# A change to a kernel

A Trainium2 kernel in raw Bass. Each change is traced through the code before it is run; then its result is given, and at the end why.

## The inputs

From the reference program:

~~~python
D_MODEL = 1024
BATCH = 1
SEQ = 512
DEPTH = 2
N_A = DEPTH // 2
N_B = DEPTH - N_A
DIFF_HEADS = 8
DIFF_HEAD_DIM = 64
DIFF_V_DIM = 2 * DIFF_HEAD_DIM
DIFF_QK_WIDTH = DIFF_HEADS * 2 * DIFF_HEAD_DIM
DIFF_V_WIDTH = DIFF_HEADS * DIFF_V_DIM
MLA_HEADS = 8
MLA_NOPE = 128
MLA_ROPE = 64
MLA_V = 128
Q_LORA = 384
KV_LORA = 256
D_FF = 4 * D_MODEL
ROPE_THETA = 10000.0
EPS = 1e-6
SUBLN_EPS = 1e-5
Q_BLOCK = 128
DEPTH_2 = 1
HEAD_DIM = 64
MIX_WIDTH = D_MODEL
GROUP_WIDTH = MIX_WIDTH // 4
CONV_WIDTH = 3
POOL_WINDOWS = (2, 4, 8, 16)
POOL_GROUP = GROUP_WIDTH // len(POOL_WINDOWS)
DSA_HEADS = GROUP_WIDTH // HEAD_DIM
IDX_HEADS = 8
IDX_DIM = 64
DSA_TOPK_MAX = 256
MOBA_HEADS = GROUP_WIDTH // HEAD_DIM
MOBA_BLOCK = 256
MOBA_TOPB_MAX = 3
REL_BUCKETS = 32
REL_MAX_DIST = 128
N_ATTN_HEADS = DSA_HEADS + MOBA_HEADS
D_FF_2 = -(-8 * D_MODEL // (3 * 256)) * 256
PLE_DIM = 256
MOBA_Q_BLOCK = 64
RMS_EPS = 1e-6
IN_COLS = sum(SPLIT_SIZES)
_drawn_inputs = setup_inputs
def setup_inputs(seed=0):
    out = dict(first_inputs(seed))
    for name, value in second_inputs(seed + 1).items():
        if name != "x":
            out[name + "_2"] = value
    return out
def setup_inputs(seed=0):
    import zlib
    import numpy as np
    out = dict(_drawn_inputs(seed))
    spreads = {}
    factors = {'lambda_q2': 8.0,
     'kv_in_norm_g': 7.063,
     'kv_norm_g': 7.062,
     'q_norm_g': 8.0,
     'pool_scale_2': 2.68,
     'g_ple_2': 23.573}
    for name, (base, spread) in spreads.items():
        noise = np.random.default_rng([zlib.crc32(name.encode()), seed]).standard_normal(out[name].shape)
        drawn = base * np.exp(spread * noise) if base else spread * noise
        out[name] = __import__('jax').numpy.asarray(drawn.astype(out[name].dtype))
    for name, factor in factors.items():
        out[name] = (out[name] * factor).astype(out[name].dtype)
    return out
~~~

## The kernel

This version passes the check below. Parts that the changes do not touch are left out, as marked.

~~~python
from contextlib import ExitStack
import numpy as np
import concourse.bass as bass
from concourse import mybir
F32 = mybir.dt.float32
F32R = mybir.dt.float32r
BF16 = mybir.dt.bfloat16
ALU = mybir.AluOpType
ACT = mybir.ActivationFunctionType
AX = mybir.AxisListType
P = 128
S = 512
QT = S // P
D = 1024
KD = D // P
# ... lines 16 to 18 left out
ROUNDS = FF // D
# ... lines 20 to 27 left out
    at = 0
# ... lines 29 to 38 left out
          ("w_in", 4, 7), ("w_in2", 5, 38), ("att2", 4, 38),
          ("w_out", 4, 8), ("proj0", 1, 4), ("gu0", 8, 16), ("dn0", 4, 8), ("gu1", 8, 16), ("dn1", 4, 8),
          ("gu2", 6, 12), ("dn2", 4, 8), ("proj1", 1, 4), ("ple", 4, 8), ("end2", 0, 0))
C, T = {}, {}
def _plan():
    c = t = 0
    for name, n_chunks, n_tiles in STAGES:
        C[name], T[name] = c, t
        c, t = c + n_chunks, t + n_tiles
    return c, t
N_CHUNKS, N_TILES = _plan()
SQUARED = (8, 8, 8, 2, 3, 8, 16, 0, 8, 8, 8, 8)
ADDED = (4, 7, 7, 1, 2, 7, 14, 0, 7, 3, 7, 3)
N_NORMS = len(SQUARED)
# ... lines 53 to 58 stand in the diff
SWAP = QKV_STEPS[CHUNK_BANKS[5:].index(0)] - 6
def head_chunk(n):
    return 6 + n if 6 + n in QKV_STEPS else None
def is_rope(c):
    return c is not None and c % 3 != 2
def score_banks(n):
    return 0 if n <= SWAP else 2
IDX_HEADS, TOPK = 8, 128
IDX_SCALE = IDX_HEADS ** -0.5 * 64 ** -0.5
HEAD_SCALE = 64 ** -0.5
ROUNDS_TOP = TOPK // 8
TAKEN = -3e38
IDX_OFF = [0, 0, 2 * P, 5 * P]
BUCKETS, MAX_DIST = 32, 128
# ... lines 73 to 80 left out
FIRST, SECOND = slice(0, KD // 2 * 256), slice(KD // 2 * 256, KD * 256)
HALVES = (slice(0, S // 2), slice(S // 2, S))
RES_DVE, RES_POOL = (0, 3, 5, 7), (1, 2, 4, 6)
# ... lines 84 to 89 left out
    pair, par = jb // 2, jb % 2
# ... lines 91 to 95 left out
DONE_AT = {t: T["w_in2"] + 37 + n for n, t in enumerate((T_JOB[0][2], T_JOB[1][2], T_DV[0], T_JOB[0][3], T_JOB[1][3], T_DV[1]))}
# ... lines 97 to 114 left out
def build(nc, wst, xT, gains, cos, sin, ident_in, mask_in, lam, pT_in, tab_in, buckets_in, pool_w_in, pool_fix_in, outT):
    ctx = ExitStack()
    with ctx:
        def sem(name):
            return ctx.enter_context(nc.semaphore(name))
        base = [(nc.sbuf_base + 31) // 32 * 32]
        top = nc.sbuf_usable_end
        def at(name, shape, dt, offset):
            return nc.alloc_sbuf_tensor_at(name, shape, dt, offset=offset)
        def sb(name, shape, dt=F32):
            n = (2 if dt == BF16 else 4) * int(np.prod(shape[1:]))
            t = at(name, shape, dt, base[0])
            base[0] += (n + 31) // 32 * 32
            assert base[0] <= top, (name, base[0], top)
            return t
        h = sb("h", [P, KD, S])
        raw = [sb(f"raw{s}", [P, CHUNK]) for s in range(2)]
        whi = [sb(f"whi{s}", [P, CHUNK], F32R) for s in range(2)]
        wlo = [sb(f"wlo{s}", [P, CHUNK], F32R) for s in range(2)]
        xa_at = base[0]
        xa_hi, xa_lo = sb("xa_hi", [P, KD, S], F32R), sb("xa_lo", [P, KD, S], F32R)
        xb_at = base[0]
        xb = sb("xb", [P, KD, 2, S], F32R)
        xb_hi, xb_lo = xb[:, :, 0, :], xb[:, :, 1, :]
        cos_t, sin_t = sb("cos_t", [P, S]), sb("sin_t", [P, S])
        rstd_at = base[0]
        rstd_f = sb("rstd_f", [P, S])
        sq_at = base[0]
        sq_tmp, ssq = sb("sq_tmp", [P, S]), sb("ssq", [P, S])
        gain = sb("gain", [P, N_GAINS])
        ident = sb("ident", [P, P])
# ... lines 146 to 151 stand in the diff
        iw = sb("iw", [P, QT, IDX_HEADS])
        top8 = sb("top8", [P, 8])
        pool_fix = sb("pool_fix", [P, 2, PAD])
        g_x2 = sb("g_x2", [P, KD])
        half_neg = sb("half_neg", [P, QT])
        lam_ab = sb("lam_ab", [P, 4])
        neg_lam = sb("neg_lam", [P, 1])
        gsub = sb("gsub", [P, 1])
        negmin = sb("negmin", [P, 2, 8])
        rowsum, rinv = sb("rowsum", [P, 2, 8]), sb("rinv", [P, 2, QT])
        coef2, eps_o = sb("coef2", [P, 2, QT]), sb("eps_o", [P, HEADS, QT])
        o_ss, o_ms, o_rstd = (sb(n, [P, QT]) for n in ("o_ss", "o_ms", "o_rstd"))
        G = base[0]
        K = 1024
        qk_raw = [at(f"qk_raw{j}", [P, 2, 2, S], F32, xb_at + (16 + 8 * j) * K) for j in range(2)]
        v_tok = at("v_tok", [P, QT, D], F32, G)
# ... lines 168 to 171 left out
        cos_r, sin_r = (at(n, [P, S], F32, G + (58 + 2 * j) * K) for j, n in enumerate(("cos_r", "sin_r")))
# ... lines 173 to 187 left out
        cq2, ck2 = (at(n, [P, 2, S], F32, G + (20 + 4 * j) * K) for j, n in enumerate(("cq2", "ck2")))
        cv = at("cv", [P, QT, 256], F32, G + 28 * K)
        dq2, dk2 = (at(n, [P, 2, S], F32, G + (32 + 4 * j) * K) for j, n in enumerate(("dq2", "dk2")))
        dv = at("dv", [P, QT, 256], F32, G + 40 * K)
        nbias = at("nbias", [P, HEADS, 2 * P], F32, G + 44 * K)
        conv_in, conv_gate, conv_y = (at(n, [P, 2, S], F32, G + (52 + 4 * j) * K)
                                      for j, n in enumerate(("conv_in", "conv_gate", "conv_y")))
# ... lines 195 to 202 left out
        probs2 = [at(f"probs2{s}", [P, ROWLEN], F32, G + o * K) for s, o in enumerate((0, 5, 59, 10))]
        pT_pair = at("pT_pair", [P, 2 * ROWLEN // P, P], F32, xa_at + 6 * K)
        pool_w = at("pool_w", [P, 2, P], F32, xa_at + 31 * K)
        gate_t, silu_t, up_t, hid_t = (at(n, [P, 2, S], F32, G + 4 * K * j)
                                       for j, n in enumerate(("gate_t", "silu_t", "up_t", "hid_t")))
# ... lines 208 to 210 left out
        p_hi, p_lo = (at(n, [P, 2, S], F32R, G + (24 + 4 * j) * K) for j, n in enumerate(("p_hi", "p_lo")))
# ... lines 212 to 221 left out
        v_tok2 = at("v_tok2", [P, QT, D], F32, G)
        qr_eo = at("qr_eo", [P, 4, S], F32, G + 16 * K)
        k_eo = at("k_eo", [P, 2, S], F32, G + 24 * K)
        rope_tmp2 = at("rope_tmp2", [P, 2, S], F32, G + 28 * K)
        table2 = at("table2", [P, 2, S], F32, G + 32 * K)
        mla_qn = [at(f"mla_qn{s}", [P, S], F32, G + 28 * K + 2 * K * s) for s in range(2)]
        mla_qr = [at(f"mla_qr{s}", [P, S], F32R, G + 32 * K + 2 * K * s) for s in range(2)]
        mla_kr = at("mla_kr", [P, S], F32R, G + 36 * K)
        mla_kr_lo = at("mla_kr_lo", [P, S], F32R, xa_at + 30 * K)
        k_eo_hi = at("k_eo_hi", [P, 2, S], F32R, xa_at + 4 * K)
        k_eo_lo = at("k_eo_lo", [P, 2, S], F32R, xa_at + 8 * K)
        mla_v = [at(f"mla_v{s}", [P, QT, P], F32, G + 24 * K + 2 * K * s) for s in range(2)]
        qr_hi = [at(f"qr_hi{j}", [P, S], F32R, xa_at + o * K) for j, o in enumerate((24, 26, 12, 28))]
        qr_lo = at("qr_lo", [P, 4, S], F32R, G + 16 * K)
        ckv = at("ckv", [P, 2, S], F32, G + 36 * K)
        ckv_hi, ckv_lo = (at(n, [P, 2, S], F32R, G + 40 * K + 4 * K * j) for j, n in enumerate(("ckv_hi", "ckv_lo")))
        cq_raw = at("cq_raw", [P, 3, S], F32, G + 48 * K)
# ... lines 239 to 244 stand in the diff
        ps = [ctx.enter_context(nc.psum_tensor(f"ps{b}", [P, S], F32)) for b in range(8)]
        STAT, BC, PT0, O_PS, OT = ps[6], ps[7], 4, ps[6], ps[7]
        MLA_O = PAIR_O = (ps[6], ps[7])
        PT, PT_LAST = ([ps[b0 + b][:, col:col + P * (i + 1)] for i, (b, col) in enumerate(((0, 0), (1, 0), (0, P), (1, 0)))]
                       for b0 in (PT0, 2))
        raw_full = [sem(f"raw_full{s}") for s in range(2)]
        whi_done = sem("whi_done")
        wlo_done = sem("wlo_done")
        tile_done = sem("tile_done")
        bank_free = [sem(f"bank_free{b}") for b in range(4)]
        first_full = [sem(f"first_full{j}") for j in range(3)]
        second_full = sem("second_full")
        first_hi = sem("first_hi")
        first_lo = sem("first_lo")
# ... lines 259 to 263 left out
        x_loaded = [sem(f"x_loaded{i}") for i in range(4)]
        x_next = sem("x_next")
        const_loaded = sem("const_loaded")
        gain_loaded = sem("gain_loaded")
        buckets_loaded = sem("buckets_loaded")
        dve_const = sem("dve_const")
        xh_done = sem("xh_done")
        xl_done = sem("xl_done")
        hid_hi = sem("hid_hi")
        hid_sq = sem("hid_sq")
        hid_lo = sem("hid_lo")
        sq_done = sem("sq_done")
        ssq_done = sem("ssq_done")
        stat_done = sem("stat_done")
        ms_done = sem("ms_done")
# ... lines 279 to 284 stand in the diff
        kr_zero = sem("kr_zero")
        lam_exp = sem("lam_exp")
        score_done = sem("score_done")
        score_free = [sem(f"score_free{c}") for c in range(2)]
        rope_hi = sem("rope_hi")
        stage_full = [sem(f"stage_full{s}") for s in range(2)]
        mla_full = [sem(f"mla_full{s}") for s in range(2)]
        v_full = [sem(f"v_full{s}") for s in range(2)]
        rope_lo = sem("rope_lo")
        kr_full = sem("kr_full")
        mask_done = sem("mask_done")
        mask_row_done = sem("mask_row_done")
        nm_done = sem("nm_done")
        ri_done = sem("ri_done")
        rc_done = sem("rc_done")
# ... lines 300 to 353 left out
        consts = [(ident[:, :], ident_in), (cos_t[:, :], cos), (sin_t[:, :], sin),
# ... lines 355 to 359 left out
        def _(sp):
# ... lines 361 to 364 left out
            def load_pairs(c0, c1):
                with sp.Fori(0, (c1 - c0) // 2) as i:
# ... lines 367 to 396 left out
            for dst, src in consts:
                sp.dma_start(dst, src).then_inc(const_loaded, 16)
# ... lines 399 to 454 left out
            for j, half in enumerate(HALVES):
# ... lines 456 to 459 left out
        def _(pe):
            def products(out, lhs_hi, lhs_lo, rhs_hi, rhs_lo, first, last):
                pe.matmul(out, lhs_hi, rhs_hi, start=first, stop=False)
# ... lines 463 to 515 left out
            def features_two(c, t0, xhi, xlo, fresh, norm, n0):
                parts = [[w[(c + j) % 2][:, :].rearrange("p (k m) -> p k m", k=KD) for w in (whi, wlo)] for j in range(2)]
                def by_high(j, k, part, start=False):
                    for a in range(2):
                        pe.matmul(ps[(t0 + 2 * j + a) % 4][:, :], parts[j][part][:, k, a * P:(a + 1) * P], xhi[:, k, :],
# ... lines 521 to 544 left out
                for j, (w_hi, _) in enumerate(parts):
                    for k in range(KD):
                        if j == 0:
                            pe.wait_ge(fresh[1], fresh[2] + k + 1)
                        elif k == 3:
                            stat(norm)
                        elif k == 6:
                            broadcast(norm)
# ... lines 553 to 561 left out
                for u in parts:
                    if 0 in halves:
                        bank_ready(t0 + u, per, i)
                    for half in halves:
                        q = slice((2 * u + half) * P, (2 * u + half + 1) * P)
                        out = ps[(t0 + u) % 4][:, half * 256:half * 256 + 256]
                        for k in range(KD):
                            mm = products(out, xhi[:, k, q], xlo[:, k, q], w_hi[:, k, :], w_lo[:, k, :],
                                          k == 0, k == KD - 1)
                    if 1 in halves:
                        mm.then_inc(tile_done, 1)
            def stat(n):
                pe.wait_ge(ssq_done, SSQ[n + 1])
                for q in range(QT):
# ... lines 576 to 581 stand in the diff
                for q in range(QT):
                    mm = pe.matmul(BC[:, q * P:(q + 1) * P], src[:, q:q + 1].to_broadcast([P, P]), ident[:, :],
                                   start=True, stop=True)
                mm.then_inc(bc_done, 1)
            def late_rstd(norm, k):
                if k == 3:
                    stat(norm)
                elif k == (4 if norm == 0 else 6):
                    if norm == 0:
                        pe.wait_ge(const_loaded, 16 * len(consts))
                    broadcast(norm)
            def linear(stage, pairs, xhi, xlo, fresh, norm=None, hook=None):
                c, t = C[stage], T[stage]
                features(c % 2, c, t, xhi, xlo, fresh=fresh, hook=hook)
                features((c + 1) % 2, c + 1, t + 2, xhi, xlo,
                         hook=(lambda k: late_rstd(norm, k)) if norm is not None else None)
                with pe.Fori(1, pairs) as i:
# ... lines 599 to 604 left out
            def mlp(stage, norm, xhi, xlo, hhi, hlo, x0, hid0, rows=False):
                c, t = C[stage], T[stage]
                def one_round(r, first):
                    for u in range(4):
                        hook = None
                        if first and u == 1:
                            hook = lambda k: broadcast(norm) if k == 4 else None
                        elif first and u == 2 and rows:
                            bias_by_distance()
                        features((c + u) % 2, c + u + 8 * r, t + 2 * u, xhi, xlo, per=16, i=r, hook=hook,
                                 fresh=(xh_done, xl_done, x0) if first and u == 0 else None)
                        if first and u == 0:
                            stat(norm)
# ... lines 618 to 621 left out
                with pe.Fori(1, ROUNDS) as r:
                    one_round(r, False)
            pe.wait_ge(zeros_done, 1)
            for _ in range(WARM):
                pe.matmul(BC[:, 0:P], zeros[:, :], zeros[:, :], start=True, stop=True)
# ... lines 627 to 672 left out
            def transposes(src, ready, n, part=range(QT), turned=False, into=PT):
                for j in part:
# ... lines 675 to 680 left out
                    for kt in range(i + 1):
                        at_kt = i - kt if turned else kt
                        mm = pe.transpose(into[i][:, at_kt * P:(at_kt + 1) * P],
                                          src[:, OFF[i] + kt * P:OFF[i] + (kt + 1) * P], ident[:, :])
                    mm.then_inc(tr_done, 1)
            def weighted(src, vals, head, n, taken):
                if not (isinstance(n, int) and n < 1):
                    pe.wait_ge(taken, n)
                for j, i in enumerate(TR_ORDER):
# ... lines 690 to 694 left out
            def turn(src, n, x_before):
# ... lines 696 to 698 left out
                for i in range(QT):
                    mm = pe.transpose(OT[:, i * P:(i + 1) * P], src[:, i, :], ident[:, :])
                mm.then_inc(ot_done, 1)
            def diff_transposes(n, part=range(QT)):
                transposes(probs[n % 2][:, 0, :], lambda j, i: (a_done, 4 * n + j + 1), n, part,
# ... lines 704 to 748 left out
            def out_last():
                k = KD - 1
                pe.wait_ge(xh_done, X["diff_o"] + KD)
                for part in (0, 1):
                    if part:
                        pe.wait_ge(xl_done, X["diff_o"] + KD)
                    for u in range(2):
                        w_hi, w_lo = (w[(C["wo_a"] + u) % 2][:, :].rearrange("p (k m) -> p k m", k=KD)[:, k, :] for w in (whi, wlo))
                        for a in range(2):
                            out, m = ps[WO_BANKS[2 * u + a]][:, :], slice(a * P, a * P + P)
                            if part:
# ... lines 760 to 851 left out
            def mla_step(par, n, scores=True):
                ready = lambda j, i: (pn_done, 4 * n + j + 1)
                if scores:
                    first = isinstance(n, int) and n == 0
                    mla_scores(1 - par, n + 1, (0, 1))
                    if first:
                        mla_scores(1 - par, n + 1, (2,))
                    transposes(mla_probs[par], ready, HEADS + n, (0, 1, 2))
                    if not first:
# ... lines 861 to 870 left out
            with pe.Fori(0, HEADS // 2 - 1) as i:
# ... lines 872 to 880 left out
            for q in range(QT):
                for j, sums in enumerate((ssq, sq_tmp)):
# ... lines 883 to 897 left out
            for q in range(QT):
                mm = pe.transpose(STAT[:, IDX_HEADS * q:IDX_HEADS * (q + 1)], ik_iw[64:64 + IDX_HEADS, q * P:(q + 1) * P],
                                  ident[64:64 + IDX_HEADS, 64:64 + IDX_HEADS])
# ... lines 901 to 935 left out
            def weighted2(pair):
# ... lines 937 to 942 left out
                for kt in range(QT):
                    for jb in (2 * pair, 2 * pair + 1):
                        _, _, v, hd = JOBS[jb]
                        half, first = slice(64 * (jb % 2), 64 * (jb % 2) + 64), pair_keys(jb, kt)
                        mm = pe.matmul(PAIR_O[pair % 2][half, P * kt:S], v[:, kt, 64 * hd:64 * hd + 64],
                                       pT_pair[:, first:first + QT - kt, :].rearrange("p k q -> p (k q)"), start=(kt == 0), stop=(kt == QT - 1))
# ... lines 949 to 991 left out
            def proj(u):
                c, t = C[f"proj{u}"], T[f"proj{u}"]
                norm = 8 + 2 * u
                at = {(0, 1): stat, (2, 0): broadcast} if u == 0 else {(1, 1): stat, (2, 1): broadcast}
                for a in range(4):
                    if u == 0 and a == 1:
                        continue
                    features(c % 2, c, t + a, p_hi, p_lo, kt=2, cols=512, n=2 if u == 0 and a == 0 else 1, a_from=a,
                             hook=lambda k: at[a, k](norm) if (a, k) in at else None)
# ... lines 1001 to 1003 left out
            def gate_up(r, n, first):
                c, t = C[f"gu{r}"], T[f"gu{r}"]
                if first:
# ... lines 1007 to 1009 left out
                with pe.Fori(2 if first else 0, n // 2) as i:
# ... lines 1011 to 1022 left out
            for r, n in enumerate(GU_TILES):
# ... lines 1024 to 1032 left out
            for j, half in enumerate(HALVES):
# ... lines 1034 to 1039 left out
        def _(act):
            def hi(c0, j, t_before):
                slot = c0 % 2
                act.wait_ge(raw_full[slot], 16 * (c0 // 2 + 1) + 8 * j)
                if not isinstance(t_before, int) or t_before > 0:
                    act.wait_ge(tile_done, t_before)
                act.activation(whi[slot][:, :], raw[slot][:, :], ACT.Copy).then_inc(whi_done, 1)
            def bank_out(t, per=0, i=0):
                act.wait_ge(bank_free[t % 4], t // 4 + 1 + (per // 4) * i)
            def x_hi(dst, src, scale):
                act.activation(dst, src, ACT.Copy, scale=scale).then_inc(xh_done, 1)
# ... lines 1051 to 1077 left out
            def take_v(c, u):
                b = CHUNK_BANKS[c] + u
                act.wait_ge(tile_done, 2 * c + u + 1)
                for half in range(2):
                    q = 2 * u + half
                    ins = act.activation(v_tok[:, q, 256 * (c // 3):256 * (c // 3) + 256],
                                         ps[b][:, 256 * half:256 * half + 256], ACT.Copy, scale=rstd_t[:, q:q + 1])
                ins.then_inc(bank_free[b], 1)
            hi(2, 0, 2)
            hi(3, 0, 4)
            act.wait_ge(rstd_t_done, 1)
            for u in range(2):
                take_v(2, u)
            hi(4, 0, 6)
            hi(5, 0, 8)
# ... lines 1093 to 1102 left out
            def copy_pT(pT, par, n, part=range(QT), src=PT):
                for j in part:
# ... lines 1105 to 1120 left out
            def head_hi(dst, n, n0, scale):
                act.wait_ge(ot_done, n0 + n + 1)
                act.activation(dst[:, n, :], OT[:, :], ACT.Copy, scale=scale).then_inc(xh_done, 1)
            def diff_step(n):
# ... lines 1125 to 1127 left out
                if c is not None:
                    hi(c + 1, 0, 2 * c)
                elif n == HEADS - 2:
                    hi(C["wo_a"] + 1, 0, T["wo_a"])
# ... lines 1132 to 1168 left out
            def residual(stage, dst, gname, ahead=False):
                c, t = C[stage], T[stage]
                for u in range(4):
                    if u >= 3 * ahead:
                        hi(c + u + 1, 0, t + 2 * u)
                    if ahead and u == 1:
                        hi(c + 3, 0, t + 4)
                    for a in range(2):
                        bank_out(t + 2 * u + a)
                        x_hi(dst[:, 2 * u + a, :], h[:, 2 * u + a, :], gname(2 * u + a))
            def mlp(stage, hhi, dst, gname, rows=False):
                c, t = C[stage], T[stage]
                def one_round(r, first, last):
                    for u in range(4):
                        if not (first and u == 1):
                            hi(c + u + 1, 8 * r, t + 2 * u + 16 * r)
                        if first and u == 0:
                            hi(c + 2, 0, t + 2)
                        if first and u == 2 and rows:
# ... lines 1188 to 1190 left out
                            act.dma_start(rows_view, bias_rows[0:HEADS, :].unsqueeze(1).to_broadcast([HEADS, P, ROWS]))\
# ... lines 1192 to 1195 left out
                    for d in range(4):
                        hi(c + d + 5, 8 * r, t + 8 + 2 * d + 16 * r)
                        if last:
                            for a in range(2):
                                k = 2 * d + a
                                bank_out(t + 8 + k, 16, r)
                                x_hi(dst[:, k, :], h[:, k, :], gname(k))
# ... lines 1203 to 1207 left out
                with act.Fori(1, ROUNDS - 1) as r:
# ... lines 1209 to 1213 left out
            hi(c + 1, 0, t)
            for k in range(KD):
                x_hi(xb_hi[:, k, :], h[:, k, :], g("attn1", k))
            hi(c + 2, 0, t + 2)
# ... lines 1218 to 1220 left out
            hi(c + 3, 0, t + 4)
            act.wait_ge(rope_done, 9)
            act.activation(k_eo_hi[0:32, :, :], k_eo[0:32, :, :], ACT.Copy).then_inc(rope_hi, 1)
            hi(c + 4, 0, t + 6)
# ... lines 1225 to 1228 left out
            hi(c + 1, 0, t)
            hi(c + 2, 0, t + 8)
            act.wait_ge(rstd_t_done, 4)
            for q in range(QT):
                for half in range(2):
                    tt = t + 8 + 2 * q + half
                    act.wait_ge(tile_done, tt + 1)
                    act.activation(v_tok2[:, q, 512 * half:512 * half + 512], ps[tt % 4][:, :], ACT.Copy,
                                   scale=rstd_t[:, 12 + q:13 + q]).then_inc(bank_free[tt % 4], 1)
            c, t = C["uq"], T["uq"]
            for u in range(3):
                hi(c + u + 1, 0, t + 4 * u)
# ... lines 1241 to 1253 left out
            def mla_copy_pT(par, n):
                for j, i in enumerate(TR_ORDER):
# ... lines 1256 to 1272 left out
            with act.Fori(0, HEADS // 2 - 1) as i:
# ... lines 1274 to 1280 left out
            for u in range(4):
                hi(c + u + 1, 0, t + (0, 2, 4, 5)[u])
# ... lines 1283 to 1290 left out
            def take_tokens(dst, tiles, first=0):
                for u, tt in enumerate(tiles, first):
                    act.wait_ge(tile_done, DONE_AT.get(tt, tt + 1))
                    for half in range(2):
                        q = 2 * u + half
                        ins = act.activation(dst[:, q, :], ps[tt % 4][:, 256 * half:256 * half + 256], ACT.Copy,
# ... lines 1297 to 1310 left out
            def copy_pT2(jb):
                n = 2 * HEADS + jb
                for j, i in enumerate(TR_ORDER):
# ... lines 1314 to 1332 left out
            hi(c + 1, 0, T["w_in2"])
            index_relu(2)
            hi(c + 2, 0, T_CK + 2)
            take_tokens(cv, (T_CV, T_CV + 1))
            index_relu(3)
            hi(c + 3, 0, T_CV + 2)
            hi(c + 4, 0, T_DQ + 2)
            exp2(0, (0, 1))
            hi(c + 5, 0, T_DK + 2)
# ... lines 1342 to 1347 left out
            for jb in range(8):
# ... lines 1349 to 1355 left out
                if jb % 2 == 0:
                    hi(c + jb // 2 + 1, 0, T_PROJ[jb - 1] + 1 if jb else DONE_AT[T_DV[1]])
# ... lines 1358 to 1364 left out
            def take_copy(dst, tt, square=None):
# ... lines 1366 to 1368 left out
                act.activation(dst, ps[tt % 4][:, :], ACT.Copy).then_inc(bank_free[tt % 4], 1)
            c, t = C["w_out"], T["w_out"]
            for u in range(4):
                hi(c + u + 1, 0, t + 2 * u)
# ... lines 1373 to 1381 left out
            def half_high(c, half, t_before):
                act.wait_ge(raw_full[c % 2], 16 * (c // 2 + 1))
                act.wait_ge(tile_done, t_before)
                part, made = ((FIRST, half_hi), (SECOND, whi_done))[half]
                act.activation(whi[c % 2][:, part], raw[c % 2][:, part], ACT.Copy).then_inc(made, 1)
            def onto_residual(gname, n0, stage):
                def part(k):
                    done, order = (res_dve, RES_DVE) if k in RES_DVE else (res_pool, RES_POOL)
                    act.wait_ge(done, len(order) * n0 + order.index(k) + 1)
# ... lines 1391 to 1394 left out
                hi(C[f"proj{n0}"] + 1, 0, T[f"proj{n0}"])
                proj(n0, (0, 1, 2))
                part(0)
                proj(n0, (3,))
                part(1)
                second_hi(0)
                for k in range(2, 6):
                    part(k)
                second_hi(1)
                for k in range(6, KD):
                    part(k)
                for k in range(KD):
                    square(k)
            onto_residual("ffn_pre", 0, "gu0")
            def take_raw(t0):
                for a in range(2):
                    act.wait_ge(tile_done, t0 + a + 1)
                    act.activation(raw_tiles[:, a, :], ps[(t0 + a) % 4][:, :], ACT.Copy).then_inc(bank_free[(t0 + a) % 4], 1)
            def take_rstd(n):
                act.wait_ge(bc_done, n + 1)
# ... lines 1415 to 1423 stand in the diff
                            take_raw(t)
                            half_high(c + 2, 1, t + 2)
                            take_rstd(9)
                        if first and s == 0:
                            act.wait_ge(raw_scaled, 2)
# ... lines 1429 to 1438 stand in the diff
                for u in range(4):
                    hi(c + u + 1, 0, t + 2 * u)
                    for a in range(2):
                        if r == 0:
                            take_copy(branch[:, 2 * u + a, :], t + 2 * u + a)
                        elif r == len(GU_TILES) - 1:
                            bank_out(t + 2 * u + a)
                            act.activation(squares2[:, 2 * u + a, :], branch[:, 2 * u + a, :], ACT.Square).then_inc(sq_done, 1)
            for r, n in enumerate(GU_TILES):
                gate_up(r, n)
                down(r)
            onto_residual("ple", 1, "ple")
            c, t = C["ple"], T["ple"]
            half_high(c + 2, 0, t + 2)
# ... lines 1453 to 1455 left out
            for u in range(4):
                if u == 1:
                    hi(c + 3, 0, t + 4)
# ... lines 1459 to 1469 left out
            for j, half in enumerate(HALVES):
# ... lines 1471 to 1473 left out
        def _(dve):
            def lo(c, slot):
                dve.wait_ge(whi_done, c + 1)
                dve.tensor_tensor(wlo[slot][:, :], raw[slot][:, :], whi[slot][:, :].bitcast(F32),
                                  ALU.subtract).then_inc(wlo_done, 1)
            def x_lo(dst, src, scale, dst_hi, n):
                dve.wait_ge(xh_done, n + 1)
                dve.scalar_tensor_tensor(out=dst, in0=src, scalar=scale, in1=dst_hi.bitcast(F32),
                                         op0=ALU.mult, op1=ALU.subtract).then_inc(xl_done, 1)
# ... lines 1483 to 1487 left out
                dve.wait_ge(ssq_done, SSQ[n] + 2)
                dve.tensor_tensor(ssq[:, :], squares[:, 0, :], squares[:, 1, :], ALU.add).then_inc(ssq_done, 1)
            def lo_halves(c, halves=(0, 1), first_hi_part=None):
                if first_hi_part is None:
                    dve.wait_ge(whi_done, c + 1)
                else:
                    dve.wait_ge(half_hi, first_hi_part)
                for half in halves:
                    part, made = ((FIRST, half_lo), (SECOND, wlo_done))[half]
                    dve.tensor_tensor(wlo[c % 2][:, part], raw[c % 2][:, part], whi[c % 2][:, part].bitcast(F32),
                                      ALU.subtract).then_inc(made, 1)
            def scale_raw(tile, a, tt):
                dve.wait_ge(bank_free[tt % 4], tt // 4 + 1)
                dve.tensor_tensor(tile, raw_tiles[:, a, :], rstd_f[:, :], ALU.mult).then_inc(raw_scaled, 1)
# ... lines 1502 to 1508 stand in the diff
            def tile_ready(t, per=0, i=0):
# ... lines 1510 to 1515 stand in the diff
                dve.tensor_tensor(wlo[slot][:, part], raw[slot][:, part], whi[slot][:, part].bitcast(F32),
                                  ALU.subtract).then_inc(made, 1)
            first_parts(0, QUARTERS[0], first_hi, 1, first_lo)
            dve.wait_ge(gain_loaded, 16)
            for k in range(KD):
                if k == 1:
                    first_parts(0, QUARTERS[1], first_hi, 2, first_lo)
                if k == 2:
                    first_parts(0, QUARTERS[2], first_hi, 3, first_lo)
                if k == 4:
                    first_parts(0, QUARTERS[3], whi_done, 1, wlo_done)
                x_lo(xa_lo[:, k, :], h[:, k, :], g("attn0", k), xa_hi[:, k, :], X["qkv"] + k)
            first_parts(1, FIRST, first_hi, 4, first_lo)
            first_parts(1, SECOND, whi_done, 2, wlo_done)
# ... lines 1530 to 1544 left out
            dve.scalar_tensor_tensor(out=neg_lam[:, :], in0=lam_ab[:, 3:4], scalar=-LAMBDA_INIT, in1=lam_ab[:, 2:3],
                                     op0=ALU.add, op1=ALU.subtract).then_inc(dve_const, 1)
            dve.tensor_tensor(g_x2[:, :], gains_all("final"), gains_all("mix_pre"), ALU.mult).then_inc(dve_const, 1)
            dve.tensor_scalar(gsub[:, :], g("subln", 0), 1.0 - LAMBDA_INIT, None, ALU.mult).then_inc(dve_const, 1)
            dve.tensor_copy(ident_b[:, :], ident[:, :]).then_inc(dve_const, 1)
# ... lines 1550 to 1558 left out
            mean_square(0, D)
            lo(2, 0)
            take_rstd(0)
            def tables(cos_n, sin_n, scale, n_before):
                for dst, src in ((cos_n, cos_t), (sin_n, sin_t)):
                    dve.scalar_tensor_tensor(out=dst[:, :], in0=src[:, :], scalar=scale, in1=rstd_f[:, :],
# ... lines 1565 to 1629 left out
            def head_lo(dst, dst_hi, n, x0, scale):
                dve.wait_ge(xh_done, x0 + n + 1)
                dve.scalar_tensor_tensor(out=dst[:, n, :], in0=OT[:, :], scalar=scale,
                                         in1=dst_hi[:, n, :].bitcast(F32),
                                         op0=ALU.mult, op1=ALU.subtract).then_inc(xl_done, 1)
# ... lines 1635 to 1658 left out
            def lo_half(part, done):
                dve.tensor_tensor(wlo[1][:, part], raw[1][:, part], whi[1][:, part].bitcast(F32),
                                  ALU.subtract).then_inc(done, 1)
# ... lines 1662 to 1680 left out
            dve.tensor_tensor(wlo[2][:, :], raw[0][:, :], whi[2][:, :].bitcast(F32), ALU.subtract).then_inc(wlo_done, 1)
# ... lines 1682 to 1684 left out
            def residual(stage, dst, dst_hi, gname, x0, ahead=False, banks=(None,) * KD):
                c, t = C[stage], T[stage]
                for u in range(4):
# ... lines 1688 to 1690 left out
                        lo(c + 3, (c + 3) % 2)
                    for a in range(2):
                        add_residual(2 * u + a, t + 2 * u + a, bank=banks[2 * u + a])
                    for a in range(2):
                        k = 2 * u + a
                        x_lo(dst[:, k, :], h[:, k, :], gname(k), dst_hi[:, k, :], x0 + k)
            def add_residual(k, t, per=0, i=0, bank=None):
                tile_ready(t, per, i)
                dve.tensor_tensor(h[:, k, :], ps[t % 4 if bank is None else bank][:, :], h[:, k, :],
                                  ALU.add).then_inc(bank_free[t % 4], 1)
            def mlp(stage, norm, dst, dst_hi, gname, x0, hid0):
                c, t = C[stage], T[stage]
                def one_round(r, first, last):
                    for u in range(4):
# ... lines 1705 to 1712 stand in the diff
                            tile_ready(tt, 16, r)
                            if not (first and u == 0 and hid0 == 0):
                                dve.wait_ge(hid_lo, hid0 + 8 * r + 2 * u + a - 1)
                            dve.scalar_tensor_tensor(out=u_tmp[:, a, :], in0=ps[tt % 4][:, :], scalar=0.0,
                                                     in1=rstd_f[:, :], op0=ALU.max, op1=ALU.mult)\
                               .then_inc(bank_free[tt % 4], 1)
                    for d in range(4):
                        lo(c + d + 5 + 8 * r, (c + d + 5) % 2)
                        for a in range(2):
                            add_residual(2 * d + a, t + 8 + 2 * d + a, 16, r)
                        if last:
                            for a in range(2):
                                k = 2 * d + a
                                x_lo(dst[:, k, :], h[:, k, :], gname(k), dst_hi[:, k, :], x0 + k)
                one_round(0, True, False)
                with dve.Fori(1, ROUNDS - 1) as r:
# ... lines 1729 to 1733 left out
            def take_scaled(dst, tt, scale=None):
                tile_ready(tt)
                if scale is None:
                    ins = dve.tensor_tensor(dst, ps[tt % 4][:, :], rstd_f[:, :], ALU.mult)
                else:
                    ins = dve.scalar_tensor_tensor(out=dst, in0=ps[tt % 4][:, :], scalar=scale, in1=rstd_f[:, :],
                                                   op0=ALU.mult, op1=ALU.mult)
                ins.then_inc(bank_free[tt % 4], 1)
            def rope_tables(n_before, scale):
                for j, src in enumerate((cos_t, sin_t)):
# ... lines 1744 to 1749 left out
            mean_square(2, D)
# ... lines 1751 to 1760 left out
            dve.tensor_tensor(k_eo_lo[0:32, :, :], k_eo[0:32, :, :], k_eo_hi[0:32, :, :].bitcast(F32), ALU.subtract)\
# ... lines 1762 to 1767 left out
            mean_square(3, 256)
# ... lines 1769 to 1775 left out
            mean_square(4, 384)
# ... lines 1777 to 1784 left out
            for u in range(2):
# ... lines 1786 to 1788 left out
                for j in range(4 if u == 0 else 0):
                    dve.wait_ge(rope_hi, j + 2)
                    dve.tensor_tensor(qr_lo[:, j, :], qr_eo[:, j, :], qr_hi[j][:, :].bitcast(F32), ALU.subtract)\
# ... lines 1792 to 1833 left out
            dve.tensor_scalar(ms_t[:, 24:28], pairs[:, :, 0], 1.0 / D, EPS, ALU.mult, ALU.add).then_inc(ms_done, 1)
            dve.wait_ge(rstd_t_done, 7)
            dve.tensor_tensor(r1_sq[:, :], rstd_t[:, 24:28], rstd_t[:, 24:28], ALU.mult).then_inc(small_done, 1)
            dve.wait_ge(small_done, 1)
            dve.scalar_tensor_tensor(out=r1_ms[:, :], in0=pairs[:, :, 1], scalar=1.0 / D, in1=r1_sq[:, :],
# ... lines 1839 to 1841 left out
            dve.wait_ge(rstd_t_done, 8)
            dve.tensor_tensor(r12[:, :], rstd_t[:, 24:28], rstd_t[:, 28:32], ALU.mult).then_inc(r12_done, 1)
# ... lines 1844 to 1853 left out
            dve.tensor_tensor(nbias[:, :, P:2 * P], nbias[:, :, P:2 * P],
                              mask[:, :].unsqueeze(1).to_broadcast([P, HEADS, P]), ALU.add).then_inc(nb_masked, 1)
# ... lines 1856 to 1861 left out
            def index_sum(i):
# ... lines 1863 to 1875 left out
                dve.tensor_tensor(diag, diag, mask[:, :], ALU.subtract).then_inc(diag_done, 1)
                dve.wait_ge(diag_done, i)
            def top_rounds(first, last):
                for n in range(first, last):
# ... lines 1880 to 1924 left out
            def pool_mean(j):
# ... lines 1926 to 1931 left out
                dve.scalar_tensor_tensor(out=pool_d[rows, a, :], in0=s_[rows, PAD:PAD + S], scalar=1.0 / w,
                                         in1=pool_v[rows, a, PAD:PAD + S], op0=ALU.mult, op1=ALU.subtract)\
# ... lines 1934 to 2012 left out
            def onto_residual(n, gname, gnext, x0, n0, c_next):
# ... lines 2014 to 2017 left out
                mean_square(n, D)
                dve.wait_ge(rstd_t_done, n + 1)
                lo_halves(c_next, (0,))
                dve.wait_ge(bc_done, n + 1)
# ... lines 2022 to 2024 left out
                def scaled(k):
                    dve.scalar_tensor_tensor(out=branch[:, k, :], in0=branch[:, k, :], scalar=g(gname, k),
                                             in1=BC[:, :], op0=ALU.mult, op1=ALU.mult).then_inc(branch_done, 1)
# ... lines 2028 to 2044 left out
            def gate_up(r, n, first):
                c, t = C[f"gu{r}"], T[f"gu{r}"]
                def pair(i):
                    for s in range(2):
                        j = HID2 + 8 * r + 2 * i + s
                        if not (first and isinstance(i, int)):
                            lo(c + s + 1 + 2 * i, (c + s + 1) % 2)
                        if first and isinstance(i, int) and s == 0:
                            sum_squares(squares2, 9)
                            lo_halves(c + 2, (0,), 2)
                            mean_square(9, D)
                            lo_halves(c + 2, (1,))
                            dve.wait_ge(rstd_f_done, 9)
                        tt = t + 2 * s
                        if first and isinstance(i, int) and s == 0:
                            scale_raw(gate_t[:, 0, :], 0, tt)
                            scale_raw(up_t[:, 0, :], 1, tt + 1)
                            continue
                        tile_ready(tt, 4, i)
                        if not (first and isinstance(i, int)):
                            dve.wait_ge(hid_sq, j - 1)
                        dve.tensor_tensor(gate_t[:, s, :], ps[tt % 4][:, :], rstd_f[:, :], ALU.mult)\
                            .then_inc(bank_free[tt % 4], 1)
                        tile_ready(tt + 1, 4, i)
                        dve.tensor_tensor(up_t[:, s, :], ps[(tt + 1) % 4][:, :], rstd_f[:, :], ALU.mult)\
                            .then_inc(bank_free[(tt + 1) % 4], 1)
                pair(0)
                with dve.Fori(1, n // 2) as i:
# ... lines 2073 to 2087 left out
            for r, n in enumerate(GU_TILES):
# ... lines 2089 to 2097 left out
            mean_square(11, D)
# ... lines 2099 to 2123 left out
            for j, half in enumerate(HALVES):
# ... lines 2125 to 2134 left out
        def _(pool):
# ... lines 2136 to 2144 left out
            def rstd(n):
                pool.wait_ge(ms_done, n + 1)
                pool.tensor_tensor(rstd_t[:, 4 * n:4 * n + 4], ms_t[:, 4 * n:4 * n + 4], half_neg[:, :], ALU.pow).then_inc(rstd_t_done, 1)
# ... lines 2148 to 2157 left out
            def rope(t, dst1, dst2, rope_tmp, per=0, i=0):
                b = (t + 1) % 4
                pool.wait_ge(bank_free[b], (t + 1) // 4 + 1 + (per // 4) * i)
                pool.tensor_tensor(dst1, dst1, rope_tmp[:, 0, :], ALU.subtract)
                pool.tensor_tensor(dst2, dst2, rope_tmp[:, 1, :], ALU.add).then_inc(rope_done, 1)
            def rope_add(c):
                raw_qk, s, b = qk_raw[c // 3 % 2], c % 3, CHUNK_BANKS[c] + 1
                pool.wait_ge(bank_free[b], CHUNK_USE[c] + 1)
                pool.tensor_tensor(raw_qk[:, 0, s, :], raw_qk[:, 0, s, :], rope_even[:, :], ALU.subtract)
# ... lines 2167 to 2169 left out
            def diff_norm(par, n, square=True):
# ... lines 2171 to 2179 left out
                pool.tensor_tensor(o_raw[par][:, :, :], o_raw[par][:, :, :],
                                   o_rstd[:, :].unsqueeze(2).to_broadcast([P, QT, P]), ALU.mult).then_inc(on_done, 1)
# ... lines 2182 to 2193 left out
            def hidden(t, hhi, hlo, hid0, r):
                for j in range(KD):
# ... lines 2196 to 2201 left out
                    pool.tensor_tensor(hlo[:, j, :], u_sq[:, a, :], hhi[:, j, :].bitcast(F32), ALU.subtract)\
                        .then_inc(hid_lo, 1)
            norm_tiles(T["wo_a"], 1)
            with pool.Fori(0, ROUNDS) as r:
# ... lines 2206 to 2220 left out
            with pool.Fori(0, ROUNDS) as r:
# ... lines 2222 to 2231 left out
            for c in range(*POOL_LO):
# ... lines 2233 to 2235 left out
                pool.tensor_tensor(wlo[c % 2][:, :], raw[c % 2][:, :], whi[c % 2][:, :].bitcast(F32),
                                   ALU.subtract).then_inc(wlo_done, 1)
            def window(dst, src, shift, low):
                pool.tensor_tensor(dst[:, low:PAD + S], src[:, low:PAD + S], src[:, low - shift:PAD + S - shift],
# ... lines 2240 to 2246 left out
            for a, windows in ((0, ((0, 1, 1), (1, 2, 3))), (1, ((2, 1, 1), (3, 2, 3), (2, 4, 7), (3, 8, 15)))):
# ... lines 2248 to 2250 left out
                for dst, shift, low in windows:
                    if steps:
                        pool.wait_ge(pool_s_done, steps)
                    window(pool_s[dst], src, shift, low)
                    src = pool_s[dst]
# ... lines 2256 to 2268 left out
            def gate_up(r, n):
                t = T[f"gu{r}"]
                def pair(i):
                    for s in range(2):
                        j = HID2 + 8 * r + 2 * i + s
                        tt = t + 2 * s + 1
                        pool.wait_ge(bank_free[tt % 4], tt // 4 + 1 + i)
                        pool.wait_ge(silu_done, j - HID2 + 1)
                        pool.wait_ge(hid_lo, j - 1)
                        pool.tensor_tensor(hid_t[:, s, :], silu_t[:, s, :], up_t[:, s, :], ALU.mult).then_inc(hid_sq, 1)
                        pool.wait_ge(hid_sq, j + 1)
                        pool.wait_ge(hid_hi, j + 1)
                        pool.tensor_tensor(xa_lo[:, 2 * i + s, :], hid_t[:, s, :],
                                           xa_hi[:, 2 * i + s, :].bitcast(F32), ALU.subtract).then_inc(hid_lo, 1)
                with pool.Fori(0, n // 2) as i:
                    pair(i)
            for r, n in enumerate(GU_TILES):
# ... lines 2286 to 2292 left out
def pack_weights(inp):
# ... lines 2294 to 2302 left out
    def put_mlp(up, down):
        for r in range(ROUNDS):
            put_all(up[:, r * D:(r + 1) * D])
            put_all(down[r * D:(r + 1) * D])
    w = inp["w_qkv_a"][0]
    for j in range(4):
        for part in range(2):
            cols = [part * D + 64 * (4 * j + comp) + 32 * half + r
                    for half in range(2) for comp in range(4) for r in range(32)]
            put(w, np.array(cols))
        put(w, 2 * D + 256 * j + np.arange(256))
# ... lines 2314 to 2321 left out
    for part in range(2):
        put(ukv, (256 * heads + 128 * part + np.arange(128)).ravel(), 2)
    put(uq, np.concatenate([(192 * heads[4 * j:4 * j + 4] + 128 + 32 * half + np.arange(32)).ravel()
                            for j in range(2) for half in range(2)]), 3)
    for part in range(2):
        put(uq, (192 * heads[4 * part:4 * part + 4] + np.arange(128)).ravel(), 3)
# ... lines 2328 to 2330 left out
    at = dict(a_in=0, a_c=256, a_b=512, pv=768, cq=1024, ck=1280, cv=1536, iq=1792, ik=2304, iw=2368, dq=2376, dk=2632, dv=2888)
# ... lines 2332 to 2335 left out
    wo = inp["w_out_2"][0].reshape(KD, P, D)
    order = np.zeros(KD, int)
    for tiles, first in ((MIX_CONV, 0), (MIX_POOL, 2), (MIX_PAIR[2:], 4), (MIX_PAIR[:2], 6)):
        order[list(tiles)] = first, first + 1
    put_all(wo[order].reshape(D, D))
# ... lines 2341 to 2393 left out
def kernel(**inputs):
# ... lines 2395 to 2400 left out
    out = nc.dram_tensor("outT", (D, S), F32, kind="ExternalOutput").ap()
# ... lines 2402 to 2404 left out
~~~

## The check

Each version is built for the chip and then run in the instruction-level simulator with its race detector on. The run must end, and the outputs must be finite and agree with the reference within bounds. A version can fail by a data race, a semaphore race, a deadlock, NaN or inf, wrong values, a read of memory that it has not written, or a refusal by the build. The simulator fills memory that was never written with NaN and refuses most reads of bytes that still belong to an earlier tile.

## Change 1, to the kernel above

~~~diff
--- before.py
+++ after.py
@@ -53,6 +53,7 @@
 SQ = [sum(SQUARED[:n]) for n in range(N_NORMS + 1)]
 SSQ = [sum(ADDED[:n]) for n in range(N_NORMS + 1)]
 STATS = [n if n < 7 else n - 1 for n in range(N_NORMS)]
+BY_DIAGONAL = (1, 2, 4, 5)
 QKV_STEPS = range(5, 12)
 CHUNK_BANKS = (0, 2, 0, 2, 0, 2, 2, 2, 2, 0, 0, 0)
 CHUNK_USE = [CHUNK_BANKS[:c].count(CHUNK_BANKS[c]) for c in range(12)]
@@ -146,6 +147,8 @@
         mask = sb("mask", [P, P])
         ident_b = sb("ident_b", [P, P], BF16)
         ones = sb("ones", [P, 1])
+        ones_w = sb("ones_w", [P, P], F32R)
+        r_hi, r_lo = sb("r_hi", [P, QT], F32R), sb("r_lo", [P, QT], F32R)
         ms_t, rstd_t = sb("ms_t", [P, QT * N_NORMS]), sb("rstd_t", [P, QT * N_NORMS])
         r1_sq, r1_ms, r12 = (sb(n, [P, QT]) for n in ("r1_sq", "r1_ms", "r12"))
         tab = sb("tab", [P, HEADS])
@@ -239,6 +242,7 @@
         cq_hi, cq_lo = (at(n, [P, 3, S], F32R, G + 54 * K + 6 * K * j) for j, n in enumerate(("cq_hi", "cq_lo")))
         mla_probs = [at(f"mla_probs{s}", [P, ROWLEN], F32, G + 38 * K + 5 * K * s) for s in range(2)]
         mla_pT = [at(f"mla_pT{s}", [P, QT, S], F32, G + 48 * K + 8 * K * s) for s in range(2)]
+        diag_hi, diag_lo = (at(n, [P, QT, P], F32R, G + (28 + 2 * j) * K) for j, n in enumerate(("diag_hi", "diag_lo")))
         u_tmp = at("u_tmp", [P, 2, S], F32, G)
         u_sq = at("u_sq", [P, 2, S], F32, G + 4 * K)
         assert G + 66 * K <= top, (G, top)
@@ -279,6 +283,9 @@
         rstd_t_done = sem("rstd_t_done")
         bc_done = sem("bc_done")
         rstd_f_done = sem("rstd_f_done")
+        parted = sem("parted")
+        diagonal_hi = sem("diagonal_hi")
+        diagonal_lo = sem("diagonal_lo")
         table_done = sem("table_done")
         rope_done = sem("rope_done")
         lam_done = sem("lam_done")
@@ -576,6 +583,13 @@
                     mm = pe.matmul(STAT[:, q:q + 1], ssq[:, q * P:(q + 1) * P], ones[:, :], start=True, stop=True)
                 mm.then_inc(stat_done, 1)
             def broadcast(n, src=None):
+                if n in BY_DIAGONAL:
+                    j = BY_DIAGONAL.index(n)
+                    pe.wait_ge(diagonal_hi, j + 1)
+                    pe.matmul(BC[:, :], ones_w[:, :], diag_hi[:, :, :].rearrange("p a b -> p (a b)"), start=True, stop=False)
+                    pe.wait_ge(diagonal_lo, j + 1)
+                    pe.matmul(BC[:, :], ones_w[:, :], diag_lo[:, :, :].rearrange("p a b -> p (a b)"), start=False, stop=True).then_inc(bc_done, 1)
+                    return
                 if src is None:
                     pe.wait_ge(rstd_t_done, n + 1)
                     src = rstd_t[:, 4 * n:4 * n + 4]
@@ -1415,9 +1429,9 @@
                 act.activation(rstd_f[:, :], BC[:, :], ACT.Copy).then_inc(rstd_f_done, 1)
             def gate_up(r, n):
                 c, t = C[f"gu{r}"], T[f"gu{r}"]
-                def pair(i, first=False):
+                def pair(i, first=False, made=False):
                     for s in range(2):
-                        if not first:
+                        if not (first or made and s == 0):
                             hi(c + s + 1, 2 * i, t + 2 * s + 4 * i)
                         if first and s == 0:
                             half_high(c + 2, 0, t + 2)
@@ -1429,10 +1443,14 @@
                         else:
                             act.wait_ge(bank_free[(t + 2 * s) % 4], (t + 2 * s) // 4 + 1 + i)
                         act.activation(silu_t[:, s, :], gate_t[:, s, :], ACT.Silu).then_inc(silu_done, 1)
+                        if first and s == 1 and r == 0:
+                            hi(c + 1, 2, t + 4)
                         act.wait_ge(hid_sq, HID2 + 8 * r + 2 * i + s + 1)
                         act.activation(xa_hi[:, 2 * i + s, :], hid_t[:, s, :], ACT.Copy).then_inc(hid_hi, 1)
                 pair(0, first=(r == 0))
-                with act.Fori(1, n // 2) as i:
+                if r == 0:
+                    pair(1, made=True)
+                with act.Fori(2 if r == 0 else 1, n // 2) as i:
                     pair(i)
             def down(r):
                 c, t = C[f"dn{r}"], T[f"dn{r}"]
@@ -1502,7 +1520,22 @@
             def mean_square(n, dim):
                 dve.wait_ge(stat_done, STATS[n] + 1)
                 dve.tensor_scalar(ms_t[:, 4 * n:4 * n + 4], STAT[:, 0:QT], 1.0 / dim, EPS, ALU.mult, ALU.add).then_inc(ms_done, 1)
+            def lay_diagonal(n):
+                j, r = BY_DIAGONAL.index(n), rstd_t[:, 4 * n:4 * n + 4]
+                def lay(dst, part, done):
+                    dve.tensor_tensor(dst[:, :, :],
+                                      ident[:, :].unsqueeze(1).to_broadcast([P, QT, P]),
+                                      part[:, :].bitcast(F32).unsqueeze(2).to_broadcast([P, QT, P]), ALU.mult).then_inc(done, 1)
+                dve.wait_ge(rstd_t_done, n + 1)
+                dve.tensor_copy(r_hi[:, :], r).then_inc(parted, 1)
+                dve.wait_ge(parted, 2 * j + 1)
+                dve.tensor_tensor(r_lo[:, :], r, r_hi[:, :].bitcast(F32), ALU.subtract).then_inc(parted, 1)
+                lay(diag_hi, r_hi, diagonal_hi)
+                dve.wait_ge(parted, 2 * j + 2)
+                lay(diag_lo, r_lo, diagonal_lo)
             def take_rstd(n, dst=None):
+                if n in BY_DIAGONAL:
+                    lay_diagonal(n)
                 dve.wait_ge(bc_done, n + 1)
                 dve.tensor_copy((rstd_f if dst is None else dst)[:, :], BC[:, :]).then_inc(rstd_f_done, 1)
                 dve.wait_ge(rstd_f_done, n + 1)
@@ -1510,6 +1543,7 @@
                 dve.wait_ge(tile_done, t + 1 + per * i)
             dve.memset(zeros[:, :], 0.0).then_inc(zeros_done, 1)
             dve.memset(ones[:, :], 1.0)
+            dve.memset(ones_w[:, :].bitcast(F32), 1.0)
             dve.memset(half_neg[:, :], -0.5).then_inc(dve_const, 1)
             def first_parts(slot, part, hi_done, n, made):
                 dve.wait_ge(hi_done, n)
@@ -1705,8 +1739,8 @@
                         if not (first and u == 1):
                             lo(c + u + 1 + 8 * r, (c + u + 1) % 2)
                         if first and u == 0:
+                            mean_square(norm, D)
                             lo(c + 2, c % 2)
-                            mean_square(norm, D)
                             take_rstd(norm)
                         for a in range(2):
                             tt = t + 2 * u + a
~~~

### Trace

1. Hunks in order.
 - `BY_DIAGONAL` names norms 1, 2, 4, 5.
 - New `ones_w` [128,128] F32R and `r_hi`, `r_lo` [128,4] F32R move every later address.
 - `diag_hi`, `diag_lo` are overlays at G+28K and G+30K, 2 KiB each.
 - Three new semaphores: `parted`, `diagonal_hi`, `diagonal_lo`.
 - PE `broadcast` gets a two-matmul branch into `BC` (`ps[7]`).
 - ACT `gate_up` issues one `hi` earlier and unrolls pair 1.
 - DVE gets `lay_diagonal` inside `take_rstd` and a memset of `ones_w`.
 - DVE `mlp` swaps `mean_square` and `lo(c + 2)`.

2. Space, since `assert G + 66 * K <= top` is tight. With CHUNK = 2048 (`FIRST`/`SECOND` end at KD*256), `h` 16K, `raw`/`whi`/`wlo` 48K, xa 32K, xb 32K, tables 4K, `rstd_f` 2K, `sq_tmp`/`ssq` 4K make 138K = 141312 bytes. After `gain`: `ident` 512, `mask` 512, `ident_b` 256, `ones` 32, `ones_w` 512, `r_hi`+`r_lo` 64, `ms_t`+`rstd_t` 384, three r1 tiles 96, `tab` 32, which is 2400. Then `iw` 128, `top8` 32, `pool_fix` 128 if PAD is 16, and the remaining small tiles 576, which is 864. Adding 66K = 67584 gives 212160 plus `gain` and the base. The Trainium skill's SBUF page gives about 208 KiB usable, 212992, leaving 832 bytes. `N_GAINS` is left out; a hundred or so columns costs about 450 bytes. The sum appears to fit by a few hundred bytes, but `sbuf_base` and `N_GAINS` are unseen, so this stays a residual risk.

3. Arithmetic of the new broadcast. The old form gives out[m,b] = sum over k of r[k,q]*ident[k,b] = r[b,q]. The new form gives sum over k of 1 * ident[k,b]*r[k,a] = r[b,a] at column a*128+b. The columns match `q * P`. `r_hi` is the rounded copy and `r_lo` the remainder; both parts are accumulated, `start=True` then `start=False`. The output is 512 fp32 columns, exactly one bank, and no other group is in `ps[7]` between them. Values agree closely with the fp32 form.

4. Operands. `lay` takes two SBUF inputs on the Vector engine, both starting at partition 0, so no quadrant conflict. `ident[:, :].unsqueeze(1).to_broadcast` has the shape idiom used for `nbias` with `mask`. `ones_w[:, :].bitcast(F32)` is memset to 1.0, which is exact in any rounding; whether the builder objects to an F32R operand filled through an F32 view cannot be read from the printed lines, though the value itself carries no low bits.

5. First writes. Who fills `ones_w` before PE reads it? The memset stands at DVE start, before `dve.memset(half_neg...).then_inc(dve_const, 1)`. The first read follows `pe.wait_ge(diagonal_hi, 1)`, raised by a far later DVE instruction on a strict FIFO queue. `ident` is read on DVE earlier by `dve.tensor_copy(ident_b[:, :], ident[:, :])`, so the load has been waited for by then. Both reads are of written bytes.

6. Counts of `parted`. For n=1, j=0: the copy raises it to 1, `wait_ge(parted, 1)` passes, the subtract raises it to 2, and `lay(diag_lo...)` waits for 2. For n=2, j=1: 3, wait 3, 4, wait 4. For n=5, j=3: 7 and 8. All increments come from one queue, and each read of a just-written tile has a completion wait, as the skill's Vector page demands for a same-engine read after write. `diagonal_hi` and `diagonal_lo` reach j+1 per norm, matching PE. The sequence requires norms to be laid in the order 1, 2, 4, 5, which is their stage order.

7. Reuse of the diagonal tiles. Can `r_hi` or `diag_hi` for j=1 be overwritten while j=0 is still read? `take_rstd` passes `dve.wait_ge(bc_done, n + 1)` before any later `lay_diagonal`, and `bc_done` rides on the second matmul; matmuls complete in program order. Both PE reads, and through them both `lay` reads, have ended.

8. Overlay with other tenants of G+28K to G+32K: `rope_tmp2` and `mla_qn`.
 - Norm 1: the first MLP uses `u_tmp` and `u_sq` at G to G+8K. Attention tiles of layer 0 precede PE's `stat`, and `mean_square` waits on `stat_done`.
 - Norm 2: the rope products need the norm-2 tables, so `rope_tmp2` appears after `bc_done`.
 - Norm 4: could Pool still read `rope_tmp2` from the key rope? ACT waits `rope_done, 9` before raising `rope_hi`, and the DVE subtraction of `k_eo_hi` stands before `mean_square(3, 256)`; its wait is in a left-out line, but the data it reads needs that `rope_hi`. Norm 4 comes later on DVE.
 - Norm 5: the last `mla_qn` is read by PE scores, complete before that `stat_done`.
 The exact placing of norm 4 against the query rope is left out; its tables scale by the same norm, so they must follow `bc_done`.

9. New wait direction: PE's broadcast now waits on DVE reaching `take_rstd`. Does DVE need a PE result past the broadcast? In `mlp`, DVE runs `lo(c + 1)`, `mean_square`, `lo(c + 2)`, `take_rstd`. `mean_square` needs `stat`, issued after u=0. `lo(c + 2)` waits `whi_done` c+3, raised by `hi(c + 2, 0, t + 2)`, which waits `tile_done` t+2, the two tiles of u=0. PE blocks inside u=1 at k=4, after both, and u=1 needs `lo(c + 1)` already issued. No cycle. Moving `mean_square` ahead of `lo(c + 2)` lets Pool work sooner; the slot's old readers have finished through the same `tile_done`. For norms 2 and 4 the DVE lines between `mean_square` and the take are left out, as is the take itself, and no fault can be read there.

10. ACT `gate_up`, r=0. In the old order pair 1, s=0 did `hi(c + 1, 2, t + 4)`. The new copy in pair 0, s=1 has identical arguments: slot (c+1)%2, chunk c+3, `raw_full` one load further, `tile_done` t+4. Before it, `half_high(c + 2, 1, t + 2)` made `whi_done` c+3, so this makes c+4; the order holds. Then pair 1 skips s=0 and does `hi(c + 2, 2, t + 6)` at s=1. With n=8 the loop runs i=2, 3, ending with `hi(c + 2, 6, ...)` for chunk c+8. Each chunk is made once.

11. Could the earlier `hi` deadlock? It stands before `act.wait_ge(hid_sq, ...)` for s=1. Tile t+3, the one that makes `tile_done` t+4, is needed by `up_t` and hence by `hid_sq` anyway, and PE does not need hidden values until `down`. Chunk c+3's raw slot was released by the work on chunk c+1, which PE already consumes. It closes without a cycle. Chunk c+1's weights in `whi` are fully read at `tile_done` t+4, even where the first two chunks are interleaved by `features_two`.

12. Weighing. No certain fault appears. The riskiest new access is `diag_hi` over `rope_tmp2` and `mla_qn`, closed by `dve.wait_ge(bc_done, n + 1)` on one side and `stat_done` on the other. Residual risks are the narrow SBUF total, the F32R fill through an F32 view, and unseen DVE lines around norms 2 and 4. The forecast is that the version passes.

Verdict before the run: it passes the check (chance of passing: 77 in 100).

### Result

The version passed the check. It also gave the right result on a Trainium2 chip.

## Why change 1 passed

A near version read memory that it had not written, or went out of bounds:

~~~text
RuntimeError: Attempt to read data for sbuf tensor cq_lo_185 (id: 142) accessed memory that's potentially conflicting with
  - diag_hi_190 (line 124, 
~~~

From that version to this one:

~~~diff
--- before.py
+++ after.py
@@ -243,5 +243,5 @@
         mla_probs = [at(f"mla_probs{s}", [P, ROWLEN], F32, G + 38 * K + 5 * K * s) for s in range(2)]
         mla_pT = [at(f"mla_pT{s}", [P, QT, S], F32, G + 48 * K + 8 * K * s) for s in range(2)]
-        diag_hi, diag_lo = (at(n, [P, QT, P], F32R, G + (60 + 2 * j) * K) for j, n in enumerate(("diag_hi", "diag_lo")))
+        diag_hi, diag_lo = (at(n, [P, QT, P], F32R, G + (28 + 2 * j) * K) for j, n in enumerate(("diag_hi", "diag_lo")))
         u_tmp = at("u_tmp", [P, 2, S], F32, G)
         u_sq = at("u_sq", [P, 2, S], F32, G + 4 * K)
~~~

The likeliest place to break was the address of `diag_hi, diag_lo`, which overlay tiles used by other stages. The passing line puts them at `G + (28 + 2 * j) * K`, so they fill G+28K to G+32K.

The near version differs only there. It used `G + (60 + 2 * j) * K`, or G+60K to G+64K. `cq_lo` is three rows of 512 fp32 at `G + 54 * K + 6 * K * j` with j = 1, so G+60K to G+66K. The message names this pair: a read of `cq_lo` meets bytes that `diag_hi` has taken. The likely writer is `lay_diagonal(4)`. Norm 4 is `mean_square(4, 384)`, and the diagonal must be laid before `bc_done` while the projection has still to multiply by `cq_lo`. The PE lines of that stage are left out.

At G+28K the tenants of that time are `rope_tmp2` and `mla_qn`. The key rope is finished before `rope_hi`, through `act.wait_ge(rope_done, 9)`. Products scaled by norm 4 come after `dve.wait_ge(bc_done, n + 1)`. That same wait keeps one diagonal from being rewritten before PE has read it.

The deciding rule, that a tile's bytes may not be taken while a read of it is outstanding, comes from the message; the ranges come from the code.

The trace in hindsight. The forecast was right. Step 8 decided it, by placing the diagonals' lifetime between `stat_done` and `bc_done`, with step 7 for their reuse.

One list in step 8 falls short: "tenants of G+28K to G+32K: `rope_tmp2` and `mla_qn`". The printed code also puts `cv` and `p_lo` there; both belong to the stages from `w_in2` on, after norm 5, so the conclusion stands.

Steps 2, 6, 9 and 10 recount correctly, including the 832 bytes.

The pass settles the doubts about the SBUF total (step 2) and the F32 view of `ones_w` (step 4). Step 8 for norm 4, step 9 for norms 2 and 4, and step 5 for the load of `ident` rested on left-out lines.

To carry over. When a new scratch tile is placed over existing offsets, work out its byte range and list every tile in it, then check each is dead from the scratch's first write to its last read. An operand of the matmuls whose scale is still being made is not yet dead.
